# Two decoder layers: gated linear attention, differential attention and MLP

A Trainium2 kernel in raw Bass, and a series of changes to it. Each change is traced through the code, then its result is given.

Each layer's weights are consumed in numbered pieces: `act` and `dve` split every piece into two parts for `pe`, in four slots (`SLOTS = 4`) tracked by `piece_used`. `pe` accumulates the pieces of a chunk in `acc[0]` or `acc[1]`, alternating by chunk, and `dve` empties a chunk and raises `acc_done`. Transposes and the attention products go through two PSUM sides, `side[0]` and `side[1]`, used in turn; `side_full` tells the readers that a side is written and `side_done` tells `pe` that it may be reopened. `act` does exponentials, squares and copies, `dve` most elementwise work, and `pool` the reciprocal square roots and the rotary turn. Dependent steps on one engine are chained through `link`, and each engine's work on a layer runs in a loop over two layers.

## The inputs

The reference program's inputs, by name, type and shape:

~~~text
x: float32 [1, 256, 2048]
positions: int32 [1, 256]
attn_norm_w: float32 [2, 2048]
w_in: float32 [2, 2048, 6160]
gla_gate_w2: float32 [2, 16, 512]
gla_gate_b: float32 [2, 512]
gla_out_norm_w: float32 [2, 256]
diff_q_norm_w: float32 [2, 128]
diff_k_norm_w: float32 [2, 128]
diff_lambda_q1: float32 [2, 128]
diff_lambda_k1: float32 [2, 128]
diff_lambda_q2: float32 [2, 128]
diff_lambda_k2: float32 [2, 128]
diff_subln_w: float32 [2, 256]
w_out: float32 [2, 2048, 2048]
mlp_norm_w: float32 [2, 2048]
w_up: float32 [2, 2048, 8192]
w_down: float32 [2, 8192, 2048]
~~~

## The kernel

This version passes the check below. Parts that the changes do not touch are left out, as marked.

~~~python
import math
import numpy as np
import concourse.bass as bass
from concourse import mybir
F32 = mybir.dt.float32
F32R = mybir.dt.float32r
I32 = mybir.dt.int32
BF16 = mybir.dt.bfloat16
ALU = mybir.AluOpType
ACT = mybir.ActivationFunctionType
AXX = mybir.AxisListType.X
P = 128
D = 2048
SEQ = 256
DEPTH = 2
T = SEQ // P
KT = D // P
CW = 512
GH, DK, DV = 4, 128, 256
DH = 4
RANK = 16
D_FF = 4 * D
IN_COLS = 2 * GH * DK + 2 * GH * DV + RANK + 3 * 1024
LR_COL = 2 * GH * DK + 2 * GH * DV
TAU = 16.0
EPS, SUB_EPS = 1e-6, 1e-5
THETA = 10000.0
MASKED = -1e30
SCALE = 128 ** -0.5
SLOTS = 4
KP = 2
IN_CHUNK = KT // KP
HALF = IN_CHUNK // 2
IN_AT = [c * CW for c in range(LR_COL // CW)] + [LR_COL + RANK + c * CW for c in range(6)]
CHUNKS = [(IN_CHUNK * c, IN_CHUNK, 0) for c in range(12)]
CHUNKS += [(12 * IN_CHUNK + HALF * k, HALF, (k // 4) * (KT // 2)) for k in range(8)]
MIX_PIECES = 12 * IN_CHUNK + 8 * HALF
BLOCKS = 4
BLOCK_PIECES = 8 * IN_CHUNK
LAYER_PIECES = MIX_PIECES + BLOCKS * BLOCK_PIECES
BLOCK_CHUNKS = 8
LAYER_CHUNKS = len(CHUNKS) + BLOCKS * BLOCK_CHUNKS
USES = ["nw", "x0", "x1", "x2", "x3", "lr", "gq", "lr_back", "lrT", "z", "gk", "diag"]
# ... lines 44 to 46 left out
HUSES = 4 * BLOCKS
NUSES = len(USES) + HUSES
PAIR = {u: n % 2 for n, u in enumerate(USES)}
NTH = {u: n // 2 + 1 for n, u in enumerate(USES)}
PER_PAIR = [(NUSES + 1 - p) // 2 for p in range(2)]
LEVEL_AT = [27, 30, 33, 37, 41, 45, 49, 52]
NORM_DMAS = 3
PARAM_DMAS = 11
STEPS = {"dve": 160, "act": 40, "pool": 64}
def build(nc, ins, out):
    (x_d, pos_d, anw_d, win_d, w2_d, gb_d, onw_d, qnw_d, knw_d, lq1_d, lk1_d, lq2_d, lk2_d, sub_d,
     wout_d, mnw_d, wup_d, wdn_d, ident_d, maskb_d, lmask_d, scanm_d, invf_d, lamc_d) = ins
    def sb(name, shape, dt=F32):
        return nc.alloc_sbuf_tensor(name, shape, dt)
# ... lines 61 to 67 left out
    with nc.sbuf_tensor("gq_t", [P, GH, SEQ], F32) as gq_t, \
            nc.sbuf_tensor("gk_t", [P, GH, SEQ], F32) as gk_t, \
            nc.sbuf_tensor("decay", [P, GH, SEQ], F32) as decay, \
            nc.sbuf_tensor("expo", [P, 2, GH, SEQ], F32) as expo, \
            nc.sbuf_tensor("q_lev", [P, 2, GH * SEQ // 2], F32) as q_lev, \
            nc.sbuf_tensor("k_lev", [P, 2, GH, SEQ], F32) as k_lev:
# ... lines 74 to 130 left out
    acc = [nc.alloc_psum_tensor(f"acc{n}", [P, T, CW], F32) for n in range(2)]
    side = [nc.alloc_psum_tensor(f"side{n}", [P, 1024], F32) for n in range(2)]
# ... lines 133 to 180 left out
    def full(u, layer):
        return side_full[PAIR[u]], layer * PER_PAIR[PAIR[u]] + NTH[u]
    def done(u, layer):
        return side_done[PAIR[u]], layer * PER_PAIR[PAIR[u]] + (NTH[u] + 1)
    def hpair(c):
        return (len(USES) + c) % 2
    def hnth(c, block, layer):
        p = hpair(c)
        first = (len(USES) + 1 - p) // 2 + c // 2 + 1
        return layer * PER_PAIR[p] + block * 2 + first
    class Chain:
        def __init__(self, eng, step, per_layer):
            self.eng, self.step, self.per_layer = eng, step, per_layer
            self.layer, self.before, self.n = 0, 0, 0
        def start_layer(self, layer, before):
            self.layer, self.before, self.n = layer, before, 0
# ... lines 197 to 201 left out
        def end_layer(self):
            if self.per_layer > self.n:
                self.eng.sem_inc(self.step, self.per_layer - self.n)
    def flat(t):
        return t.rearrange("p a b -> p (a b)")
    def halves(t, s):
        b = t.rearrange("p (n two s) -> p n two s", two=2, s=s)
        n = 1024 // (2 * s)
        return b[:, :, 0, :], b[:, :, 1, :], b[:, :, 0, s - 1:s].broadcast_to([P, n, s])
    with nc.Block() as block:
        @block.sync
        def _(sp):
# ... lines 214 to 223 left out
            with sp.Fori(0, DEPTH) as layer:
                sp.wait_ge(piece_used, layer * (LAYER_PIECES - 6 * SLOTS) + 1)
                def bc(ap):
                    return ap.partition_broadcast(P)
                for dst, src in (
                        (nw_rows[0:16, :], anw_d[layer].rearrange("(k p) -> k p", p=P)),
                        (nw_rows[16:32, :], mnw_d[layer].rearrange("(k p) -> k p", p=P)),
                        (nw_rows[32:36, :], gb_d[layer].rearrange("(k p) -> k p", p=P))):
                    sp.dma_start(dst, src).then_inc(norms_in, 16)
                before = layer * LAYER_PIECES
                for n in range(SLOTS):
# ... lines 235 to 272 left out
        def _(pe):
# ... lines 274 to 293 left out
            with pe.Fori(0, DEPTH) as layer:
                before = layer * LAYER_PIECES
                at = [0, 0]
                def pieces(upto, needs={}):
                    while at[0] < upto:
                        first, count, k0 = CHUNKS[at[1]]
                        if at[0] in needs:
                            pe.wait_ge(*done(needs[at[0]], layer))
                        left = (xt_high, xt_low) if at[1] < 12 else (mt_high, mt_low)
                        piece(at[0], before, first, count, k0, left, at[1] % 2,
                              layer * LAYER_CHUNKS + (at[1] + 1))
                        at[0] += 1
                        if at[0] == first + count:
                            at[1] += 1
                def open_side(u):
                    pe.wait_ge(side_done[PAIR[u]], layer * PER_PAIR[PAIR[u]] + NTH[u])
                    return side[PAIR[u]]
                def full_sem(u):
                    return side_full[PAIR[u]]
                def transpose_chunk(u, src):
                    s = open_side(u)
                    for j in range(4):
                        for t in range(T):
                            last = pe.transpose(s[:, j * SEQ + t * P:j * SEQ + (t + 1) * P],
                                                src[:, t, j * P:(j + 1) * P], ident[:])
                    last.then_inc(full_sem(u), 1)
                pe.wait_ge(norms_in, layer * (NORM_DMAS * 16) + NORM_DMAS * 16)
                s = open_side("nw")
                pe.sem_inc(layer_open, 1)
# ... lines 323 to 346 left out
                def chunk_taken(c):
                    pe.wait_ge(acc_done, layer * LAYER_CHUNKS + (2 + c + 1))
# ... lines 349 to 352 left out
                for t in range(T):
                    last = pe.matmul(s[:, t * CW:t * CW + RANK], lr_t[:, t * P:(t + 1) * P],
                                     ident[0:RANK, 0:RANK], start=True, stop=True)
                last.then_inc(full_sem("lr_back"), 1)
                pieces(12)
                s = open_side("lrT")
                pe.wait_ge(*done("lr_back", layer))
                for t in range(T):
                    last = pe.transpose(s[0:RANK, t * P:(t + 1) * P], lr_s[:, t, :], ident[:])
# ... lines 362 to 403 left out
                for h in range(GH):
                    last = pe.matmul(s[:, h * DV:(h + 1) * DV], att[:, 2 * h * P:(2 * h + 1) * P],
                                     v[:, 0, h * DV:(h + 1) * DV], start=True, stop=True)
                last.then_inc(full_sem("go0"), 1)
                s = open_side("go1")
                for h in range(GH):
                    o = s[:, h * DV:(h + 1) * DV]
                    pe.matmul(o, att[:, 1024 + h * P:1024 + (h + 1) * P], v[:, 0, h * DV:(h + 1) * DV],
                              start=True, stop=False)
                    last = pe.matmul(o, att[:, (2 * h + 1) * P:(2 * h + 2) * P],
                                     v[:, 1, h * DV:(h + 1) * DV], start=False, stop=True)
                last.then_inc(full_sem("go1"), 1)
                def turned(n):
                    pe.wait_ge(rope_ready, layer * 4 + (n + 1))
                pieces(64)
                turned(0)
                transpose_chunk("dq0", stage[:, 0])
                pieces(68)
                pe.wait_ge(*done("go0", layer))
                pe.wait_ge(*done("go1", layer))
                transpose_chunk("gy0", y[:, :, 0:CW])
                pieces(69)
                transpose_chunk("gy1", y[:, :, CW:2 * CW])
                pieces(72)
                turned(1)
                transpose_chunk("dq1", stage[:, 1])
                pieces(79)
                turned(2)
                transpose_chunk("dk0", stage[:, 0])
                def score(h):
                    s = open_side(f"score{h}")
                    for m in range(2):
                        o = s[:, m * CW:m * CW + 384]
                        q, k = dq_t[:, 2 * h + m, :], dk_t[:, 2 * h + m, :]
                        pe.matmul(o[:, 0:P], q[:, 0:P], k[:, 0:P], start=True, stop=True)
                        last = pe.matmul(o[:, P:384], q[:, P:SEQ], k, start=True, stop=True)
                    last.then_inc(full_sem(f"score{h}"), 1)
                def turn_weights(h):
                    s = open_side(f"w{h}")
                    pe.wait_ge(w_ready, layer * DH + (h + 1))
                    for j in range(3):
                        base = (h % 2) * 768
                        last = pe.transpose(s[:, j * P:(j + 1) * P],
                                            att[:, base + j * P:base + (j + 1) * P], ident[:])
                    last.then_inc(full_sem(f"w{h}"), 1)
                def head_out(h):
                    s = open_side(f"do{h}")
                    pe.wait_ge(*done(f"w{h}", layer))
                    chunk_taken(10 + h // 2)
                    w, cols = w_t[:, h % 2, :], slice(h * 256, (h + 1) * 256)
                    pe.matmul(s[:, 0:256], w[:, 0:P], v[:, 0, cols], start=True, stop=True)
                    pe.matmul(s[:, 256:512], w[:, P:2 * P], v[:, 0, cols], start=True, stop=False)
                    pe.matmul(s[:, 256:512], w[:, 2 * P:3 * P], v[:, 1, cols], start=False,
                              stop=True).then_inc(full_sem(f"do{h}"), 1)
                pieces(84)
                pe.wait_ge(*done("dq0", layer))
                pe.wait_ge(*done("dk0", layer))
                score(0)
                pieces(87)
                turned(3)
                transpose_chunk("dk1", stage[:, 1])
                score(1)
                pieces(89)
                turn_weights(0)
                pieces(91)
                pe.wait_ge(*done("dq1", layer))
                pe.wait_ge(*done("dk1", layer))
                score(2)
                pieces(93)
                head_out(0)
                pieces(94)
                turn_weights(1)
                pieces(96, {})
                score(3)
                pieces(97, {96: "gy0", 98: "gy1"})
                head_out(1)
                pieces(98)
# ... lines 481 to 500 left out
                def mlp_block(blk, is_first):
                    before = layer * LAYER_PIECES + blk * BLOCK_PIECES + MIX_PIECES
                    chunks = layer * LAYER_CHUNKS + blk * BLOCK_CHUNKS + len(CHUNKS)
                    def turn_inner(c):
                        p = hpair(c)
                        pe.wait_ge(side_done[p], hnth(c, blk, layer))
                        pe.wait_ge(relu_h, layer * HUSES + blk * 4 + (c + 1))
                        for j in range(4):
                            for t in range(T):
                                last = pe.transpose(
                                    side[p][:, j * SEQ + t * P:j * SEQ + (t + 1) * P],
                                    stage[:, c % 2, t, j * P:(j + 1) * P], ident[:])
                        last.then_inc(side_full[p], 1)
                    for c in range(8):
                        left = (xt_high, xt_low) if c < 4 else (mt_high, mt_low)
                        for i in range(IN_CHUNK):
                            if i == 2 and 1 <= c <= 4:
                                turn_inner(c - 1)
                            if i == 2 and c == 0 and is_first:
                                chunk_taken(19)
                                transpose_chunk("m3", x[:, :, 3 * CW:4 * CW])
                            if i % 2 == 0 and c == 0 and is_first:
                                pe.wait_ge(*done(f"m{i // 2}", layer))
                            if i % 2 == 0 and c == 4:
                                pe.wait_ge(side_done[hpair(i // 2)], hnth(i // 2, blk, layer) + 1)
                            piece(IN_CHUNK * c + i, before, IN_CHUNK * c, IN_CHUNK, 0, left, c % 2,
                                  chunks + (c + 1))
                mlp_block(0, True)
                with pe.Fori(1, BLOCKS) as blk:
                    mlp_block(blk, False)
        @block.scalar
        def _(act):
            for c in range(4):
                cols = slice(c * CW, (c + 1) * CW)
                act.dma_start(x[:, :, cols], x_d[0].rearrange("(t p) n -> p t n", p=P)[:, :, cols]
                              ).then_inc(x_in[c], 16)
            for dst, src in ((invf[:], invf_d), (lmask[:], lmask_d), (scanm[:], scanm_d),
                             (maskb[:], maskb_d)):
                act.dma_start(dst, src).then_inc(const_in, 16)
            act.dma_start(pos[:], pos_d[0].rearrange("(t p) -> p t", p=P),
                          allow_slow_non_contiguous=True).then_inc(const_in, 16)
            link = Chain(act, act_step, STEPS["act"])
            for p in range(2):
                act.sem_inc(side_done[p], 1)
            def split(n, before):
# ... lines 546 to 548 left out
            with act.Fori(0, DEPTH) as layer:
                link.start_layer(layer, 0)
                at = [0]
                def pieces(upto):
                    while at[0] < upto:
                        split(at[0], layer * LAYER_PIECES)
                        at[0] += 1
                def source(u):
                    act.wait_ge(*full(u, layer))
                    return side[PAIR[u]]
                def done_sem(u):
                    return side_done[PAIR[u]]
                def squared(t):
                    return tmp[:].bitcast(BF16)[:, t * D:(t + 1) * D]
                def normed_high(u, c, w0):
                    s = source(u)
                    for j in range(4):
                        last = act.activation(xt_high[:, 4 * c + j, :], s[:, j * SEQ:(j + 1) * SEQ],
                                              ACT.Copy, scale=nwt[:, w0 + 4 * c + j:w0 + 4 * c + j + 1])
                    last.then_inc(side_high, 1)
                s = source("nw")
                act.activation(nwt[:], s[:, 0:36], ACT.Copy).then_inc(done_sem("nw"), 1)
                act.wait_ge(*done("nw", layer))
                normed_high("x0", 0, 0)
# ... lines 573 to 577 left out
                act.wait_ge(params_in, layer * (PARAM_DMAS * 16) + PARAM_DMAS * 16)
                act.activation(mt_high[:, :, 0:RANK], wlr[:], ACT.Copy).then_inc(wlr_h, 1)
                pieces(6)
                normed_high("x3", 3, 0)
# ... lines 582 to 591 left out
                pieces(12)
                s = source("lr")
                act.activation(lr_t[:], s[0:RANK, 0:SEQ], ACT.Copy).then_inc(done_sem("lr"), 1)
                pieces(14)
                s = source("gq")
                act.activation(flat(gq_t[:]), s[:], ACT.Copy).then_inc(done_sem("gq"), 1)
                pieces(16)
                s = source("lrT")
                act.activation(lr_t[:], s[0:RANK, 0:SEQ], ACT.Copy).then_inc(done_sem("lrT"), 1)
                pieces(19)
                act.wait_ge(*done("z", layer))
                e1 = flat(expo[:, 1])
                link(act.activation(e1, flat(decay[:]), ACT.Abs))
                link(act.activation(e1, e1, ACT.Exp, scale=-1.0))
                act.activation(e1, e1, ACT.Ln, bias=1.0).then_inc(z_abs, 1)
                pieces(22)
                s = source("gk")
                act.activation(flat(gk_t[:]), s[:], ACT.Copy).then_inc(done_sem("gk"), 1)
                pieces(24)
                act.wait_ge(angle_ready, layer + 1)
                act.activation(sinb[:], tmp[:, 1024:1152].rearrange("p (t f) -> p t f", t=T), ACT.Sin)
                act.activation(cosb[:], tmp[:, 1024:1152].rearrange("p (t f) -> p t f", t=T), ACT.Sin,
                               scale=0.5).then_inc(sin_ready, 1)
                def level_exp(n):
                    act.wait_ge(lev_arg, layer * 8 + (n + 1))
                    e = flat(expo[:, n % 2])
                    act.activation(e, e, ACT.Exp, scale=1.0 / TAU).then_inc(lev_exp, 1)
                def gate(c):
                    act.wait_ge(acc_done, layer * LAYER_CHUNKS + (2 + 4 + c + 1))
                    act.activation(stage[:, c], y[:, :, c * CW:(c + 1) * CW], ACT.Exp,
                                   scale=-1.0).then_inc(gate_exp, 1)
                for n, a in enumerate(LEVEL_AT):
                    pieces(a + 1)
                    level_exp(n)
                    if n == 1:
                        pieces(34)
                        s = source("level0")
                        act.activation(att[:, 1024:1536], s[:, 0:CW],
                                       ACT.Copy).then_inc(done_sem("level0"), 1)
                    if n == 5:
                        pieces(46)
# ... lines 633 to 635 left out
                def junk256(n):
                    return junk[:, 2 * n:2 * n + 2, :].rearrange("p a b -> p (a b)")
                def qk_squares(n):
                    if n == 0:
                        act.wait_ge(g_ss, layer * T + T)
                    else:
                        act.wait_ge(qk_ss, layer * 4 + n)
                    act.wait_ge(acc_done, layer * LAYER_CHUNKS + (2 + 6 + n + 1))
                    for t in range(T):
                        for j in range(4):
                            last = act.activation(junk[:, t * 4 + j, :], stage[:, n % 2, t, j * P:(j + 1) * P],
                                                  ACT.Square, scale=P ** -0.5,
                                                  accum_out=dss[:, n, t * 4 + j:t * 4 + j + 1])
                    last.then_inc(qk_ss, 1)
                def operand(u, k0):
                    s = source(u)
                    act.activation(mt_high[:, k0:k0 + 4, :].rearrange("p a b -> p (a b)"), s[:],
                                   ACT.Copy).then_inc(side_high, 1)
                def copy_qk(u, dst, c):
                    s = source(u)
                    act.activation(dst[:, 4 * c:4 * c + 4, :].rearrange("p a b -> p (a b)"), s[:],
                                   ACT.Copy).then_inc(done_sem(u), 1)
                for t in range(T):
                    pieces(62 + t)
                    s = source(f"go{t}")
                    if t:
                        act.wait_ge(g_ss, layer * T + t)
                    for h in range(GH):
                        last = act.activation(junk256(h), s[:, h * DV:(h + 1) * DV], ACT.Square,
                                              scale=DV ** -0.5, accum_out=gss[:, t, h:h + 1])
                    last.then_inc(g_ss, 1)
                qk_squares(0)
                pieces(68)
                copy_qk("dq0", dq_t, 0)
                pieces(69)
                qk_squares(1)
                pieces(72)
                operand("gy0", 0)
                pieces(73)
                operand("gy1", 4)
                pieces(76)
                copy_qk("dq1", dq_t, 1)
                pieces(77)
                qk_squares(2)
                pieces(83)
                copy_qk("dk0", dk_t, 0)
                pieces(85)
                qk_squares(3)
                def softmax_exp(h):
                    act.wait_ge(smax_ready, layer * DH + (h + 1))
                    base = (h % 2) * 768
                    for m in range(2):
                        for t in range(T):
                            a, b = base + m * 384 + (P if t else 0), base + m * 384 + (384 if t else P)
                            last = act.activation(att[:, a:b], att[:, a:b], ACT.Exp, scale=SCALE,
                                                  bias=nmax[:, h, m, t:t + 1],
                                                  accum_out=ssum[:, h, m, t:t + 1])
                    last.then_inc(exp_ready, 1)
                def copy_weights(h):
                    s = source(f"w{h}")
                    act.activation(w_t[:, h % 2, :], s[:, 0:384], ACT.Copy).then_inc(done_sem(f"w{h}"), 1)
                def out_squares(h):
                    s = source(f"do{h}")
                    if h:
                        act.wait_ge(o_ss, layer * DH + h)
                    for t in range(T):
                        last = act.activation(junk256(t), s[:, t * 256:(t + 1) * 256], ACT.Square,
                                              scale=256 ** -0.5, accum_out=oss[:, h, t:t + 1])
                    last.then_inc(o_ss, 1)
                pieces(88)
                softmax_exp(0)
                pieces(90)
                copy_qk("dk1", dk_t, 1)
                pieces(92)
                softmax_exp(1)
                pieces(93)
                copy_weights(0)
                pieces(96)
                softmax_exp(2)
                pieces(97)
                out_squares(0)
                pieces(98)
                copy_weights(1)
                pieces(101)
                softmax_exp(3)
                out_squares(1)
# ... lines 722 to 738 left out
                def mlp_block(blk, is_first):
                    before = layer * LAYER_PIECES + blk * BLOCK_PIECES + MIX_PIECES
                    chunks = layer * LAYER_CHUNKS + blk * BLOCK_CHUNKS + (len(CHUNKS) + 2)
                    for r in range(BLOCK_PIECES):
                        if is_first and r == 2:
                            normed_high("m2", 2, 16)
                        if is_first and r == 6:
                            normed_high("m3", 3, 16)
                        if is_first and r in (7, 8):
                            t = r - 7
                            act.wait_ge(acc_done, layer * LAYER_CHUNKS + (2 + len(CHUNKS)))
                            act.activation(squared(t), x[:, t, :], ACT.Square, scale=D ** -0.5,
                                           accum_out=xss[:, t:t + 1]).then_inc(x_ss, 1)
                        if r % 8 == 4 and 8 < r <= 36:
                            c = r // 8 - 1
                            act.wait_ge(acc_done, chunks + (c + 1))
                            act.activation(stage[:, c % 2], stage[:, c % 2],
                                           ACT.Square).then_inc(relu_h, 1)
                        if r % 8 == 6 and 8 < r <= 38:
                            c = r // 8 - 1
                            act.wait_ge(side_full[hpair(c)], hnth(c, blk, layer))
                            act.activation(mt_high[:, 4 * c:4 * c + 4, :].rearrange("p a b -> p (a b)"),
                                           side[hpair(c)][:], ACT.Copy).then_inc(side_high, 1)
                        split(r, before)
# ... lines 763 to 767 left out
        def _(dve):
# ... lines 769 to 775 left out
            with dve.Fori(0, DEPTH) as layer:
                link.start_layer(layer, 0)
                at = [0]
                def pieces(upto):
                    while at[0] < upto:
                        split(at[0], layer * LAYER_PIECES)
                        at[0] += 1
                def source(u):
                    dve.wait_ge(*full(u, layer))
                    return side[PAIR[u]]
                def done_sem(u):
                    return side_done[PAIR[u]]
                def normed_low(u, c, w0, nth):
                    s = source(u)
                    dve.wait_ge(side_high, layer * (len(OPERANDS) + HUSES) + nth)
                    for j in range(4):
                        k = 4 * c + j
                        last = dve.scalar_tensor_tensor(
                            out=xt_low[:, k, :], in0=s[:, j * SEQ:(j + 1) * SEQ],
                            scalar=nwt[:, w0 + k:w0 + k + 1], in1=xt_high[:, k, :].bitcast(F32),
                            op0=ALU.mult, op1=ALU.subtract)
                    last.then_inc(done_sem(u), 1)
                def operand(u, k0, nth):
                    s = source(u)
                    dve.wait_ge(side_high, layer * (len(OPERANDS) + HUSES) + nth)
                    dve.tensor_tensor(
                        mt_low[:, k0:k0 + 4, :].rearrange("p a b -> p (a b)"), s[:],
                        mt_high[:, k0:k0 + 4, :].rearrange("p a b -> p (a b)").bitcast(F32),
                        ALU.subtract).then_inc(done_sem(u), 1)
                def chunk_ready(c):
                    first, count, _ = CHUNKS[c]
                    dve.wait_ge(piece_used, layer * LAYER_PIECES + (SLOTS + first + count))
                def take(c, dst, times=None):
                    chunk_ready(c)
                    for t in range(T):
                        last = dve.tensor_scalar(dst[:, t, :], acc[c % 2][:, t, :], xrs[:, 0, t:t + 1],
                                                 times, ALU.mult, ALU.mult if times else ALU.bypass)
                    last.then_inc(acc_done, 1)
                def add_to_x(parity, c):
                    cols = x[:, :, c * CW:(c + 1) * CW]
                    dve.tensor_tensor(cols, acc[parity][:], cols, ALU.add).then_inc(acc_done, 1)
# ... lines 817 to 819 left out
                dve.wait_ge(params_in, layer * (PARAM_DMAS * 16) + PARAM_DMAS * 16)
                link(dve.tensor_tensor(tmp[:, 512:768], tmp[:, 0:256], tmp[:, 256:512], ALU.mult))
                dve.reduce_sum(lam_s[:], tmp[:, 512:768].rearrange("p (a b) -> p a b", a=2),
                               axis=AXX).then_inc(lam_sum, 1)
                pieces(4)
                normed_low("x2", 2, 0, 3)
                dve.wait_ge(wlr_h, layer + 1)
                dve.tensor_tensor(mt_low[:, :, 0:RANK], wlr[:], mt_high[:, :, 0:RANK].bitcast(F32),
                                  ALU.subtract).then_inc(wlr_ready, 1)
                pieces(6)
                normed_low("x3", 3, 0, 4)
                pieces(10)
                dve.wait_ge(lam_exp, layer + 1)
                dve.scalar_tensor_tensor(out=nlam[:], in0=lam_e[:, 1:2], scalar=lamc[:, 0:1],
                                         in1=lam_e[:, 0:1], op0=ALU.subtract, op1=ALU.subtract)
                link(dve.tensor_scalar(subw[:], subw[:], lamc[:, 1:2], None, ALU.mult))
                pieces(12)
                dve.wait_ge(x_rs, layer * 2 + 1)
                take(0, stage[:, 0], DK ** -0.5)
                pieces(14)
                s = source("lr_back")
                for t in range(T):
                    last = dve.tensor_scalar(lr_s[:, t, :], s[:, t * CW:t * CW + RANK],
                                             xrs[:, 0, t:t + 1], None, ALU.mult)
                last.then_inc(done_sem("lr_back"), 1)
                pieces(17)
                dve.wait_ge(const_in, 5 * 16)
                link(dve.tensor_copy(posf[:], pos[:]))
                ang = tmp[:, 1024:1152].rearrange("p (t f) -> p t f", t=T)
                turns = tmp[:, 1152:1280].rearrange("p (t f) -> p t f", t=T)
                whole = tmp[:, 1280:1408].bitcast(I32).rearrange("p (t f) -> p t f", t=T)
                for t in range(T):
                    last = dve.tensor_scalar(ang[:, t], invf[:], posf[:, t:t + 1], None, ALU.mult)
                link(last)
                link(dve.tensor_scalar(whole, ang, 1.0 / (2 * math.pi), None, ALU.mult))
                link(dve.tensor_copy(turns, whole))
                two_pi = 2 * math.pi
                c1 = 6.28125
                c2 = float(np.float32(np.round((two_pi - c1) * 2 ** 21) / 2 ** 21))
                c3 = float(np.float32(two_pi - c1 - c2))
                for c in (c1, c2, c3):
                    link(dve.scalar_tensor_tensor(out=ang, in0=turns, scalar=-c, in1=ang,
                                                  op0=ALU.mult, op1=ALU.add))
                for op, by in ((ALU.is_gt, -two_pi), (ALU.is_lt, two_pi)):
                    edge = math.pi if by < 0 else -math.pi
                    link(dve.tensor_scalar(turns, ang, edge, by, op, ALU.mult))
                    link(dve.tensor_tensor(ang, ang, turns, ALU.add))
                dve.tensor_scalar(ang, ang, 3.1415925, -3.1415925, ALU.min, ALU.max).then_inc(angle_ready, 1)
                pieces(19)
                s = source("z")
                for h in range(GH):
                    last = dve.tensor_scalar(decay[:, h, :], s[:, h * SEQ:(h + 1) * SEQ],
                                             nwt[:, 32 + h:33 + h], None, ALU.add)
                last.then_inc(done_sem("z"), 1)
                pieces(20)
                take(1, stage[:, 1])
# ... lines 876 to 891 left out
                        def end(c):
                            return b4[:, :, c, 63:64].broadcast_to([P, GH, 64])
# ... lines 894 to 908 left out
                def merge(n):
                    s = source(f"level{n}")
                    half = P >> n
                    shape = [P, GH * T, 64 // half, half]
                    dst = att[:, 0:1024].rearrange("p (b m two s) -> p b m two s", b=GH * T, two=2,
                                                   s=half)[:, :, :, 1, :]
                    mask = lmask[:, (n - 1) * 64:n * 64].bitcast(I32).rearrange(
                        "p (o m s) -> p o m s", o=1, s=half).broadcast_to(shape)
                    data = s[:, 0:512].rearrange("p (b m s) -> p b m s", b=GH * T, s=half)
                    dve.sem_inc(merge_open, 1)
                    dve.copy_predicated(dst, mask, data).then_inc(done_sem(f"level{n}"), 1)
                def diagonal():
                    s = source("diag")
# ... lines 922 to 925 left out
                    dve.copy_predicated(att[:, 0:1024].rearrange("p (b i) -> p b i", b=GH * T), mask,
                                        s[:].rearrange("p (b i) -> p b i", b=GH * T)
                                        ).then_inc(done_sem("diag"), 1)
                def gate_part(c, t):
                    if t == 0:
# ... lines 931 to 943 left out
                link(dve.tensor_tensor(cosb[:], cosb[:], cosb[:], ALU.mult))
                dve.tensor_scalar(cosb[:], cosb[:], -2.0, 1.0, ALU.mult, ALU.add).then_inc(trig_ready, 1)
                dve.tensor_scalar(nsin[:], sinb[:], -1.0, None, ALU.mult).then_inc(trig_ready, 1)
                pieces(33)
                level_args(2)
# ... lines 949 to 986 left out
                for t in range(T):
# ... lines 988 to 991 left out
                    for h in range(GH):
                        cols = y[:, t, h * DV:(h + 1) * DV]
                        last = dve.scalar_tensor_tensor(out=cols, in0=s[:, h * DV:(h + 1) * DV],
                                                        scalar=grs[:, t, h:h + 1], in1=cols,
                                                        op0=ALU.mult, op1=ALU.mult)
                    last.then_inc(done_sem(f"go{t}"), 1)
                pieces(68)
                take(7, stage[:, 1])
# ... lines 1000 to 1003 left out
                pieces(76)
                dve.wait_ge(*full("dq0", layer))
                take(8, stage[:, 0])
                pieces(84)
                dve.wait_ge(*full("dq1", layer))
                take(9, stage[:, 1])
                def softmax_max(h):
                    s = source(f"score{h}")
                    if h >= 2:
                        dve.wait_ge(*full(f"w{h - 2}", layer))
                    sc = att[:, (h % 2) * 768:(h % 2 + 1) * 768].rearrange("p (m n) -> p m n", m=2)
                    mask = maskb[:].rearrange("p (o n) -> p o n", o=1).broadcast_to([P, 2, 384])
                    ins = dve.tensor_tensor(sc, s[:].rearrange("p (m n) -> p m n", m=2)[:, :, 0:384],
                                            mask, ALU.add)
                    ins.then_inc(done_sem(f"score{h}"), 1)
                    dve.wait_ge(*done(f"score{h}", layer))
                    dve.reduce_max(smax[:, h, :, 0], sc[:, :, 0:P], axis=AXX)
                    link(dve.reduce_max(smax[:, h, :, 1], sc[:, :, P:384], axis=AXX))
                    dve.tensor_scalar(nmax[:, h], smax[:, h], -SCALE, None,
                                      ALU.mult).then_inc(smax_ready, 1)
                def softmax_diff(h):
                    dve.wait_ge(exp_ready, layer * DH + (h + 1))
                    base = (h % 2) * 768
                    link(dve.reciprocal(srec[:, h], ssum[:, h]))
                    link(dve.tensor_scalar(lrec[:, h], srec[:, h, 1, :], nlam[:], None, ALU.mult))
                    parts = [(0, base, base + P), (1, base + P, base + 384)]
                    for t, a, b in parts:
                        last = dve.tensor_scalar(att[:, a + 384:b + 384], att[:, a + 384:b + 384],
                                                 lrec[:, h, t:t + 1], None, ALU.mult)
                    link(last)
                    for t, a, b in parts:
                        last = dve.scalar_tensor_tensor(out=att[:, a:b], in0=att[:, a:b],
                                                        scalar=srec[:, h, 0, t:t + 1],
                                                        in1=att[:, a + 384:b + 384],
                                                        op0=ALU.mult, op1=ALU.add)
                    last.then_inc(w_ready, 1)
                def head_norm(h):
                    s = source(f"do{h}")
                    dve.wait_ge(o_rs, layer * DH + (h + 1))
                    for t in range(T):
                        last = dve.scalar_tensor_tensor(out=y[:, t, h * 256:(h + 1) * 256],
                                                        in0=s[:, t * 256:(t + 1) * 256],
                                                        scalar=ors[:, h, t:t + 1], in1=subw[:],
                                                        op0=ALU.mult, op1=ALU.mult)
                    last.then_inc(done_sem(f"do{h}"), 1)
                def mixed(k):
                    chunk_ready(12 + k)
                    add_to_x(k % 2, k % 4)
                pieces(88)
                softmax_max(0)
                pieces(90)
                softmax_diff(0)
                pieces(91)
                softmax_max(1)
                pieces(92)
                take(10, v[:, :, 0:CW])
                pieces(94)
                softmax_diff(1)
                pieces(95)
                softmax_max(2)
                pieces(98)
                head_norm(0)
                softmax_diff(2)
                pieces(100)
                softmax_max(3)
                take(11, v[:, :, CW:1024])
                pieces(103)
# ... lines 1071 to 1091 left out
                def mlp_block(blk, is_first):
                    before = layer * LAYER_PIECES + blk * BLOCK_PIECES + MIX_PIECES
                    highs = layer * (len(OPERANDS) + HUSES) + blk * 4 + len(OPERANDS)
                    for r in range(BLOCK_PIECES):
                        if is_first and r == 2:
                            normed_low("m2", 2, 16, 11)
                        if is_first and r == 6:
                            normed_low("m3", 3, 16, 12)
                        if r == 3:
                            dve.wait_ge(piece_used, before + SLOTS)
                            add_to_x(1, 3)
                        if r % 8 == 3 and r > 8:
                            c = r // 8 - 1
                            dve.wait_ge(piece_used, before + (SLOTS + IN_CHUNK * (c + 1)))
                            if c < 4:
                                if is_first and c == 0:
                                    dve.wait_ge(x_rs, layer * 2 + 2)
                                for t in range(T):
                                    last = dve.tensor_scalar(stage[:, c % 2, t, :], acc[c % 2][:, t, :],
                                                             xrs[:, 1, t:t + 1], 0.0, ALU.mult, ALU.max)
                                last.then_inc(acc_done, 1)
                            else:
                                add_to_x(c % 2, c - 4)
                        if r % 8 == 6 and 8 < r <= 38:
                            c = r // 8 - 1
                            dve.wait_ge(side_full[hpair(c)], hnth(c, blk, layer))
                            dve.wait_ge(side_high, highs + (c + 1))
                            dve.tensor_tensor(
                                mt_low[:, 4 * c:4 * c + 4, :].rearrange("p a b -> p (a b)"),
                                side[hpair(c)][:],
                                mt_high[:, 4 * c:4 * c + 4, :].rearrange("p a b -> p (a b)").bitcast(F32),
                                ALU.subtract).then_inc(side_done[hpair(c)], 1)
                        split(r, before)
# ... lines 1125 to 1131 left out
        def _(pool):
# ... lines 1133 to 1143 left out
            with pool.Fori(0, DEPTH) as layer:
# ... lines 1145 to 1147 left out
                rsqrt(xrs[:, 0, :], xrs0[:], xss[:], x_rs)
                pool.memset(att[:, 0:1024], 0.0).then_inc(att_zero, 1)
                def level(n):
                    pool.wait_ge(lev_exp, layer * 8 + (n + 1))
# ... lines 1152 to 1199 left out
                def turn(n):
# ... lines 1201 to 1207 left out
                    def table(tab, a, b):
                        return tab[:, n // 2, :, a:b].rearrange("p t (o d) -> p t o d", o=1).broadcast_to(
                            [P, T, 4, b - a])
# ... lines 1211 to 1217 left out
                    pool.tensor_tensor(stage[:, n % 2].rearrange("p t c -> p (t c)"), tmp[:, 0:1024],
                                       tmp[:, 1024:2048], ALU.add).then_inc(rope_ready, 1)
                for n in range(4):
                    turn(n)
# ... lines 1222 to 1227 left out
OPERANDS = ["x0", "x1", "x2", "x3", "gy0", "gy1", "dy0", "dy1", "m0", "m1", "m2", "m3"]
NAMES = ["x", "positions", "attn_norm_w", "w_in", "gla_gate_w2", "gla_gate_b", "gla_out_norm_w",
         "diff_q_norm_w", "diff_k_norm_w", "diff_lambda_q1", "diff_lambda_k1", "diff_lambda_q2",
         "diff_lambda_k2", "diff_subln_w", "w_out", "mlp_norm_w", "w_up", "w_down"]
def constants():
# ... lines 1233 to 1247 left out
    return {"c_ident": np.eye(P, dtype=np.float32), "c_maskb": maskb, "c_lmask": lmask,
            "c_scanm": scanm, "c_invf": np.tile(invf.astype(np.float32), (P, 1)), "c_lamc": lamc}
def kernel(**inputs):
# ... lines 1251 to 1255 left out
    args = [nc.dram_tensor(n, a.shape, mybir.dt.from_np(a.dtype), kind="ExternalInput").ap()
            for n, a in arrays.items()]
    out = nc.dram_tensor("out", (1, SEQ, D), F32, kind="ExternalOutput").ap()
# ... lines 1259 to 1262 left out
~~~

## The check

Each version is built for the chip and then run in the instruction-level simulator with its race detector on. The run must end, and the outputs must be finite and agree with the reference within bounds. A version can fail by a data race (a PSUM bank conflict among them), a semaphore race, a deadlock, NaN or inf, wrong values, a read of memory that it has not written, or a refusal by the build. The simulator fills memory that was never written with NaN and refuses most reads of bytes that still belong to an earlier tile.

## Change 1, to the kernel above

~~~diff
--- before.py
+++ after.py
@@ -427,7 +427,7 @@
                 pieces(72)
                 turned(1)
                 transpose_chunk("dq1", stage[:, 1])
-                pieces(79)
+                pieces(80)
                 turned(2)
                 transpose_chunk("dk0", stage[:, 0])
                 def score(h):
@@ -459,13 +459,13 @@
                 pe.wait_ge(*done("dq0", layer))
                 pe.wait_ge(*done("dk0", layer))
                 score(0)
-                pieces(87)
+                pieces(88)
                 turned(3)
                 transpose_chunk("dk1", stage[:, 1])
                 score(1)
                 pieces(89)
                 turn_weights(0)
-                pieces(91)
+                pieces(92)
                 pe.wait_ge(*done("dq1", layer))
                 pe.wait_ge(*done("dk1", layer))
                 score(2)
@@ -609,8 +609,8 @@
                 act.activation(flat(gk_t[:]), s[:], ACT.Copy).then_inc(done_sem("gk"), 1)
                 pieces(24)
                 act.wait_ge(angle_ready, layer + 1)
-                act.activation(sinb[:], tmp[:, 1024:1152].rearrange("p (t f) -> p t f", t=T), ACT.Sin)
-                act.activation(cosb[:], tmp[:, 1024:1152].rearrange("p (t f) -> p t f", t=T), ACT.Sin,
+                act.activation(sinb[:], att[:, 1024:1152].rearrange("p (t f) -> p t f", t=T), ACT.Sin)
+                act.activation(cosb[:], att[:, 1024:1152].rearrange("p (t f) -> p t f", t=T), ACT.Sin,
                                scale=0.5).then_inc(sin_ready, 1)
                 def level_exp(n):
                     act.wait_ge(lev_arg, layer * 8 + (n + 1))
@@ -665,10 +665,10 @@
                                               scale=DV ** -0.5, accum_out=gss[:, t, h:h + 1])
                     last.then_inc(g_ss, 1)
                 qk_squares(0)
-                pieces(68)
-                copy_qk("dq0", dq_t, 0)
                 pieces(69)
                 qk_squares(1)
+                pieces(70)
+                copy_qk("dq0", dq_t, 0)
                 pieces(72)
                 operand("gy0", 0)
                 pieces(73)
@@ -704,9 +704,8 @@
                     last.then_inc(o_ss, 1)
                 pieces(88)
                 softmax_exp(0)
-                pieces(90)
+                pieces(92)
                 copy_qk("dk1", dk_t, 1)
-                pieces(92)
                 softmax_exp(1)
                 pieces(93)
                 copy_weights(0)
@@ -836,18 +835,12 @@
                 pieces(12)
                 dve.wait_ge(x_rs, layer * 2 + 1)
                 take(0, stage[:, 0], DK ** -0.5)
-                pieces(14)
-                s = source("lr_back")
-                for t in range(T):
-                    last = dve.tensor_scalar(lr_s[:, t, :], s[:, t * CW:t * CW + RANK],
-                                             xrs[:, 0, t:t + 1], None, ALU.mult)
-                last.then_inc(done_sem("lr_back"), 1)
-                pieces(17)
+                pieces(13)
                 dve.wait_ge(const_in, 5 * 16)
                 link(dve.tensor_copy(posf[:], pos[:]))
-                ang = tmp[:, 1024:1152].rearrange("p (t f) -> p t f", t=T)
-                turns = tmp[:, 1152:1280].rearrange("p (t f) -> p t f", t=T)
-                whole = tmp[:, 1280:1408].bitcast(I32).rearrange("p (t f) -> p t f", t=T)
+                ang = att[:, 1024:1152].rearrange("p (t f) -> p t f", t=T)
+                turns = att[:, 1152:1280].rearrange("p (t f) -> p t f", t=T)
+                whole = att[:, 1280:1408].bitcast(I32).rearrange("p (t f) -> p t f", t=T)
                 for t in range(T):
                     last = dve.tensor_scalar(ang[:, t], invf[:], posf[:, t:t + 1], None, ALU.mult)
                 link(last)
@@ -860,6 +853,13 @@
                 for c in (c1, c2, c3):
                     link(dve.scalar_tensor_tensor(out=ang, in0=turns, scalar=-c, in1=ang,
                                                   op0=ALU.mult, op1=ALU.add))
+                pieces(14)
+                s = source("lr_back")
+                for t in range(T):
+                    last = dve.tensor_scalar(lr_s[:, t, :], s[:, t * CW:t * CW + RANK],
+                                             xrs[:, 0, t:t + 1], None, ALU.mult)
+                last.then_inc(done_sem("lr_back"), 1)
+                pieces(16)
                 for op, by in ((ALU.is_gt, -two_pi), (ALU.is_lt, two_pi)):
                     edge = math.pi if by < 0 else -math.pi
                     link(dve.tensor_scalar(turns, ang, edge, by, op, ALU.mult))
@@ -1053,9 +1053,8 @@
                 softmax_max(0)
                 pieces(90)
                 softmax_diff(0)
-                pieces(91)
+                pieces(92)
                 softmax_max(1)
-                pieces(92)
                 take(10, v[:, :, 0:CW])
                 pieces(94)
                 softmax_diff(1)
~~~

The change moves the angle scratch from `tmp` to `att`, puts part of the angle code ahead of `lr_back`, places `copy_qk("dq0", dq_t, 0)` after `qk_squares(1)`, and shifts several `pieces` counts. Two things are to be checked: whether `att[:, 1024:1408]` has no other user until both `Sin` activations have read it, and whether `act`'s splits before that copy need only pieces issued before `gy1` opens.

`dve` keeps `ang`, `turns` and `whole` in `att[:, 1024:1408]` and raises `angle_ready` with the closing clamp; both `Sin` activations follow that wait. `pool.memset(att[:, 0:1024], 0.0)` and the two `copy_predicated` calls stop at column 1024. The next writers are act's own `level0` copy, behind `source("level0")`, which `pe` raises after `lev_ready`, and `pool` raises that after act's `lev_exp`, an increment behind both `Sin` reads, and `softmax_max(1)`, whose scores `pe` issues after `done("dk0")`, an act increment behind both `Sin` reads. Last layer's transposes of `att` ended before `source("x3")` passed, since matmuls complete in program order (the Trainium skill, TensorE: Matmul & The Clock Gate). The columns have no second user.

Sides alternate, so `gy1` reopens the side of `dq0` and waits for act's copy. `pe` has then issued pieces 0 to 68. act's `pieces(70)` ends with piece 69, over the slot of piece 65. `qk_squares(1)` needs `acc_done` 2 + 6 + 1 + 1 = 10, which is `take(7, stage[:, 1])` and needs pieces 0 to 63. Likewise `pieces(92)` ends over the slot of piece 87, and `pe` has issued through 88 before `turn_weights(0)`. These splits find their slots free.

Verdict: it passes the check.

Result: the version passed the check.

## Change 2, on top of change 1

~~~diff
--- before.py
+++ after.py
@@ -415,7 +415,7 @@
                 last.then_inc(full_sem("go1"), 1)
                 def turned(n):
                     pe.wait_ge(rope_ready, layer * 4 + (n + 1))
-                pieces(64)
+                pieces(66)
                 turned(0)
                 transpose_chunk("dq0", stage[:, 0])
                 pieces(68)
@@ -602,7 +602,9 @@
                 act.wait_ge(*done("z", layer))
                 e1 = flat(expo[:, 1])
                 link(act.activation(e1, flat(decay[:]), ACT.Abs))
+                pieces(20)
                 link(act.activation(e1, e1, ACT.Exp, scale=-1.0))
+                pieces(21)
                 act.activation(e1, e1, ACT.Ln, bias=1.0).then_inc(z_abs, 1)
                 pieces(22)
                 s = source("gk")
@@ -665,10 +667,10 @@
                                               scale=DV ** -0.5, accum_out=gss[:, t, h:h + 1])
                     last.then_inc(g_ss, 1)
                 qk_squares(0)
+                pieces(68)
+                copy_qk("dq0", dq_t, 0)
                 pieces(69)
                 qk_squares(1)
-                pieces(70)
-                copy_qk("dq0", dq_t, 0)
                 pieces(72)
                 operand("gy0", 0)
                 pieces(73)
~~~

The change has `pe` issue two more pieces before `turned(0)`, spreads two `pieces` calls between the `Abs`, `Exp` and `Ln` activations, and puts `copy_qk("dq0", dq_t, 0)` back ahead of `qk_squares(1)`. Two things are to be checked: whether splitting pieces 19 and 20 depends on nothing that waits for `z_abs`, and whether pieces 64 and 65 can be issued without waiting for the `dq0` transposes.

`pieces(20)` and `pieces(21)` split pieces 19 and 20, over the slots of pieces 15 and 16. `dve` goes from `done_sem("z")` through `pieces(20)` to `take(1, stage[:, 1])`, and `chunk_ready(1)` asks for 4 + 16 = 20, so `pe` issues through piece 15 without `z_abs`. Piece 16 has both halves from `pieces(19)`, and chunk 2 accumulates in `acc[0]`, emptied by `take(0, stage[:, 0], DK ** -0.5)`. The next side use, `gk`, needs `take(1, ...)` and the side that act freed with `lrT` before `Abs`. What is made from `gk_t` comes after act's `pieces(22)`, hence after piece 17. The splits hang on nothing behind `z_abs`.

Pieces 64 and 65 accumulate in `acc[0]`, whose chunk 6 is taken once `qk_squares(0)` has seen `acc_done` reach 9. act splits both inside `pieces(68)`, in front of `copy_qk("dq0", dq_t, 0)`; the last, piece 67, takes the slot of piece 63. `dve` has split them by the end of its own `pieces(68)`, ahead of its `dq0` wait behind `pieces(76)`. `pe` can issue both, then the transposes.

Verdict: it passes the check.

Result: the version passed the check.

## Change 3, on top of change 1

~~~diff
--- before.py
+++ after.py
@@ -415,7 +415,7 @@
                 last.then_inc(full_sem("go1"), 1)
                 def turned(n):
                     pe.wait_ge(rope_ready, layer * 4 + (n + 1))
-                pieces(64)
+                pieces(66)
                 turned(0)
                 transpose_chunk("dq0", stage[:, 0])
                 pieces(68)
@@ -427,7 +427,7 @@
                 pieces(72)
                 turned(1)
                 transpose_chunk("dq1", stage[:, 1])
-                pieces(80)
+                pieces(79)
                 turned(2)
                 transpose_chunk("dk0", stage[:, 0])
                 def score(h):
~~~

The change has `pe` issue two more pieces before `turned(0)` and one piece fewer before `turned(2)`. Two things are to be checked: whether `rope_ready` can reach the count for `turned(2)` when `pe` has issued only 79 pieces, and whether pieces 64 and 65 can be split and accumulated without waiting for the `dq0` transposes.

`turned(2)` waits for `rope_ready` `layer * 4 + 3`. act copies `dq1` after `pieces(76)`, and `pieces(77)` then splits piece 76 over the slot of piece 72. `qk_squares(2)` asks `acc_done` for 2 + 6 + 2 + 1 = 11, which is `take(8, stage[:, 0])`; its `chunk_ready(8)` needs pieces 0 to 71, and `dve` gets there after `pieces(76)` and `full("dq0", layer)`. `pe` issues 72 to 78 behind the `dq1` transposes. Pieces 77 and 78 are split in act's `pieces(83)` and dve's `pieces(84)`, over the slots of 73 and 74. Piece 79 completes chunk 9, which `take(9, stage[:, 1])` and the count 12 of `qk_squares(3)` need, one turn later. The third turn needs none of it.

Pieces 64 and 65 accumulate in `acc[0]`, whose chunk 6 is taken when `acc_done` is 9, as `qk_squares(0)` requires. act splits them in `pieces(69)`, before `copy_qk("dq0", dq_t, 0)`. `dve` has split them by the end of `pieces(68)`, before its `dq0` wait behind `pieces(76)`. Both are issued ahead of the `dq0` transposes.

Verdict: it passes the check.

Result: the version passed the check.

## Change 4, on top of change 1

~~~diff
--- before.py
+++ after.py
@@ -415,7 +415,7 @@
                 last.then_inc(full_sem("go1"), 1)
                 def turned(n):
                     pe.wait_ge(rope_ready, layer * 4 + (n + 1))
-                pieces(64)
+                pieces(66)
                 turned(0)
                 transpose_chunk("dq0", stage[:, 0])
                 pieces(68)
@@ -835,12 +835,18 @@
                 pieces(12)
                 dve.wait_ge(x_rs, layer * 2 + 1)
                 take(0, stage[:, 0], DK ** -0.5)
-                pieces(13)
+                pieces(14)
+                s = source("lr_back")
+                for t in range(T):
+                    last = dve.tensor_scalar(lr_s[:, t, :], s[:, t * CW:t * CW + RANK],
+                                             xrs[:, 0, t:t + 1], None, ALU.mult)
+                last.then_inc(done_sem("lr_back"), 1)
+                pieces(17)
                 dve.wait_ge(const_in, 5 * 16)
                 link(dve.tensor_copy(posf[:], pos[:]))
-                ang = att[:, 1024:1152].rearrange("p (t f) -> p t f", t=T)
-                turns = att[:, 1152:1280].rearrange("p (t f) -> p t f", t=T)
-                whole = att[:, 1280:1408].bitcast(I32).rearrange("p (t f) -> p t f", t=T)
+                ang = tmp[:, 1024:1152].rearrange("p (t f) -> p t f", t=T)
+                turns = tmp[:, 1152:1280].rearrange("p (t f) -> p t f", t=T)
+                whole = tmp[:, 1280:1408].bitcast(I32).rearrange("p (t f) -> p t f", t=T)
                 for t in range(T):
                     last = dve.tensor_scalar(ang[:, t], invf[:], posf[:, t:t + 1], None, ALU.mult)
                 link(last)
~~~

The change has `pe` issue two more pieces before `turned(0)`, inserts an `lr_back` scaling block and `pieces(17)` ahead of the angle code, and places `ang`, `turns` and `whole` in `tmp`. Two things are to be checked: whether the `Sin` activations read the buffer in which `dve` leaves `ang`, and whether `side_done` is incremented exactly once per layer for `lr_back`.

`dve` leaves the angles in `tmp[:, 1024:1152]`, while both `Sin` activations still read `att[:, 1024:1152]`, so the sines are not those of the angles. That fault comes later: act waits for `angle_ready`, which `dve` raises only after everything discussed next.

The version it starts from already has an `lr_back` block behind the loop over `c1, c2, c3`, and the diff adds another in front, so `dve` runs two. `lr_back` and `z` both use `side[1]`, with `NTH` 4 and 5. `side_done[1]` starts at 1; `x0`, `x2`, `lr` and the first block bring it to 5. That is `done("lr_back")`, which frees `pe` for `lrT`, and also the count on which `open_side("z")` waits.

`pe` can therefore write `z` into `side[1]` while `dve` is in the angle code. The second block then reads `s[:, t * CW:t * CW + RANK]` from `side[1]` behind `source("lr_back")`, a `side_full[1]` count of 4 that was met before the first block. Nothing orders this read against the `z` matmuls in the same banks and partitions: a data race.

Verdict: it fails with a data race.

Result: the version failed with a data race.

~~~text
PsumBankConflict: PSUM bank conflict (core 0): DVE READ(side1) and the earlier PE WRITE(side1) both use PSUM bank 6, partitions 0-31, and nothing orders them: the earlier instruction is PE instruction #275 and engine DVE is only synchronized with PE instructions through #249. Two engines may not access one 2048-byte PSUM bank within the same 32-partition quadrant at the same time, reads included and whether or not their bytes overlap (here partitions 0-127 on PE and 0-127 on DVE): the bank is one single-ported RAM per partition and the hardware does not arbitrate. On trn2 the NEFF runs to completion and NRT reports TRAINIUM_NC_ERROR_TYPE_PSUM_COLLISION (NRT_EXEC_COMPLETED_WITH_ERR, code 1004), a colliding read can return corrupted data and a colliding Activation or DVE write is mostly dropped; measured for every pairing of a PE write, an Activation read or write and a DVE read or write in one block, clean across quadrants and across banks. Order the two with a semaphore wait, or put them on different banks. (neuron-cc's scheduler fences such pairs, in a pass concourse does not run; Tile serializes the accesses to each PSUM bank.)
[cut]
~~~
